# A change to a kernel

A Trainium2 kernel in raw Bass. Each change is traced through the code before it is run; then its result is given, and at the end why.

## The inputs

From the reference program:

~~~python
D_MODEL = 1024
BATCH = 1
SEQ = 256
DEPTH = 2
HEAD_DIM = 64
N_SB = 6
N_DSA = 6
N_IDX = 8
IDX_DIM = 64
TOPK_MAX = 256
N_HG = 4
HG_DK = 128
HG_DV = 64
D_FF = 4 * D_MODEL
ROPE_THETA = 500000.0
ROT_DIM = HEAD_DIM // 4
Q_BLOCK = 128
HG_CHUNK = 64
EPS = 1e-6
F_MIN = 1e-12
NEG = -1e30
W_SB = N_SB * HEAD_DIM
W_DSA = N_DSA * HEAD_DIM
W_HF = N_HG * HG_DK
W_HV = N_HG * HG_DV
IDX_SCALE = (IDX_DIM * N_IDX) ** -0.5
SPLITS = (W_SB, W_SB, W_SB,
          W_DSA, HEAD_DIM, HEAD_DIM,
          N_IDX * IDX_DIM, IDX_DIM, N_IDX,
          W_HF, W_HF, W_HV, W_HV,
          D_MODEL, D_MODEL, D_MODEL)
D_IN = sum(SPLITS)
DEPTH_2 = 1
MEM_LEN = 256
GRID_W = 64
NA_HEADS = D_MODEL // (2 * HEAD_DIM)
NA_WIN_ROWS = 8
NA_WIN_COLS = 16
DIL_PAIRS = ((128, 1), (512, 4), (2048, 16))
DIL_GROUPS = len(DIL_PAIRS)
DIL_HEADS_PER_GROUP = D_MODEL // (4 * HEAD_DIM)
DIL_HEADS = DIL_GROUPS * DIL_HEADS_PER_GROUP
DIL_BLOCK = 128
MEM_HEADS = 4
T5_BUCKETS = 32
T5_MAX_DIST = 1024
def setup_inputs(seed=0):
    out = dict(first_inputs(seed))
    for name, value in second_inputs(seed + 1).items():
        if name != "x":
            out[name + "_2"] = value
    return out
def setup_inputs(seed=0):
    import zlib
    import numpy as np
    out = dict(_drawn_inputs(seed))
    spreads = {}
    factors = {'norm_mix': 3.234,
     'qn_dsa': 5.829,
     'kn_dsa': 6.961,
     'hgrn_lb': 3.562,
     'hgrn_onorm': 4.469,
     'g_mix_2': 8.0,
     'qk_gain_2': 4.251,
     't5_table_2': 4.041,
     'g_mem_2': 8.0,
     'b_r1_2': 64.0,
     'b_r2_2': 34.768,
     'na_rpb_2': 4.558,
     'g_ffn_2': 8.0}
    for name, (base, spread) in spreads.items():
        noise = np.random.default_rng([zlib.crc32(name.encode()), seed]).standard_normal(out[name].shape)
        drawn = base * np.exp(spread * noise) if base else spread * noise
        out[name] = jnp.asarray(drawn.astype(out[name].dtype))
    for name, factor in factors.items():
        out[name] = (out[name] * factor).astype(out[name].dtype)
    return out
~~~

## The kernel

This version passes the check below. Parts that the changes do not touch are left out, as marked.

~~~python
import math
from contextlib import ExitStack
import numpy as np
import concourse.bass as bass
from concourse import mybir
F32 = mybir.dt.float32
U32 = mybir.dt.uint32
ALU = mybir.AluOpType
ACT = mybir.ActivationFunctionType
AX = mybir.AxisListType
P = 128
T = 256
NT = T // P
D = 1024
KD = D // P
DEPTH = 2
HD = 64
# ... lines 18 to 33 left out
D_FF = 4 * D
# ... lines 35 to 38 left out
N_EXP, N_GRP, EPG = 32, 4, 8
D_EXP = 512
DIL = ((128, 1), (512, 4), (2048, 16))
SLOTS = 4
# ... lines 43 to 54 stand in the diff
def projections(l):
# ... lines 56 to 113 left out
class Banks:
# ... lines 115 to 117 left out
        self.turn, self.long_turn = 0, 0
        self.at = {}
    def give(self, key, long=False, told=True):
# ... lines 121 to 127 left out
    def give_at(self, key, b, told=True):
        assert key not in self.at, key
        self.at[key] = (b, self.uses[b], self.fulls[b] if told else None)
        self.uses[b] += 1
        self.fulls[b] += told
    def bank(self, key):
        return self.at[key][0]
    def full(self, key):
        b, _, f = self.at[key]
        return self.full_sem[b], f + 1
    def freed(self, key):
        b, u, _ = self.at[key]
        return self.free_sem[b], u + 1
    def before(self, key):
        b, u, _ = self.at[key]
        return self.free_sem[b], u
def build(nc, a, out):
    ctx = ExitStack()
    with ctx:
        ctx.enter_context(nc.allow_non_contiguous_dma(reason="parameter columns of a few KiB"))
        def sb(name, shape, dt=F32):
            return ctx.enter_context(nc.sbuf_tensor(name, shape, dt))
        def sem(name):
            return ctx.enter_context(nc.semaphore(name))
# ... lines 152 to 163 stand in the diff
            def cut(self, *dims):
                n = math.prod(dims)
                v = self.tile[:, self.at:self.at + n]
                self.at += n
                assert self.at <= self.end, self.at
                if len(dims) == 2:
                    v = v.rearrange("p (a b) -> p a b", a=dims[0])
# ... lines 171 to 192 stand in the diff
        eps_c = s_(1)
        ss, sd, rs = s_(7, NT), s_(7, NT), s_(7, NT)
# ... lines 195 to 254 left out
        M.at = REGION - 4096
        a_sums = [M.cut(5, 2, P) for _ in range(2)]
        C = Cutter(region, REGION)
        xn2, aux = C.cut(NT, D), C.cut(NT, D)
        PP, kv = C.cut(NT, IN2), C.cut(NT, 512)
        PT = C.cut(24, T)
        na_bias = C.cut(NA_HEADS, 6, GRID)
        dil_bias = C.cut(12, 384)
        xn2_flat = xn2.rearrange("p i d -> p (i d)")
        aux_flat = aux.rearrange("p i d -> p (i d)")
        PT_flat = PT.rearrange("p c t -> p (c t)")
        hT_flat = hT[:, :, :].rearrange("p k t -> p (k t)")
# ... lines 267 to 269 left out
        squares = xn2_flat[:, 0:1536]
        gT_flat = gT.rearrange("p m t -> p (m t)")
        t5_onehot, t5_tab = gT_flat[0:32, 2048:3584], gT_flat[0:32, 5120:5132]
# ... lines 273 to 301 stand in the diff
        kv_dram = nc.dram_tensor("mem_kv_rows", [P, NT * 512], F32, kind="Internal").ap()
        na_dram = nc.dram_tensor("na_bias_rows", [GRID, NA_ROW], F32, kind="Internal").ap()
# ... lines 304 to 308 left out
        slot_full = [sem(f"slot{j}_full") for j in range(MSLOTS)]
        pool_slot_full = [sem(f"pool_slot{j}_full") for j in range(MSLOTS)]
        (x_late_loaded, first_half_loaded, down_chunk_used, consts_loaded, x_loaded, first_loaded, eps_set, act_step, dve_step, ss_ready, ffn_squared, ffn_summed,
         rs_ready, diag_ready, log1p_ready, exp_z_ready, sp_ready, sba_ready, head_sums, head_std, R_ready, sig_ready, f_ready,
         logf_ready, level_exponents, level_exps, level_ready, o_sums, o_std, og_ready, rel_used, rowmax_ready,
# ... lines 314 to 320 stand in the diff
             "logf_ready level_exponents level_exps level_ready o_sums o_std og_ready rel_used rowmax_ready "
             "exps_ready probs_ready probsT_used gates_ready mix_ready hid_ready lb_shifted lb_exps "
# ... lines 323 to 329 stand in the diff
        NCH = len(chunks)
# ... lines 331 to 345 left out
        bk = Banks(bank_full, bank_free)
# ... lines 347 to 437 left out
        for pair in range(KD):
# ... lines 439 to 481 left out
# ... lines 482 to 489 stand in the diff
        for q in range(QUADS):
# ... lines 491 to 493 left out
            for j in range(2):
                bk.give_at((2, "up", q, j), 2 + j)
                for c in range(3):
# ... lines 497 to 502 stand in the diff
            bk.give_at((2, "turn", q), 2)
# ... lines 504 to 527 left out
        N_MIX, N_MEM, N_MLP, N_P, N_FFN = (0, 3), 1, (2, 4), 5, 6
# ... lines 529 to 553 left out
        def load_expert(queue, q, ex):
# ... lines 555 to 558 left out
            queue.dma_start(dst, src).then_inc(slot_full[q], 16)
        def load_own_chunks(queue, own):
            for m in own:
                if m >= MSLOTS:
                    queue.wait_ge(*exp_last[m - MSLOTS])
                elif EXP_SLOT[m] < SLOTS:
                    queue.wait_ge(*last_use[NCH - SLOTS + (EXP_SLOT[m] - NCH) % SLOTS])
                else:
                    queue.wait_ge(*bk.freed((2, "pair", KD - 1)))
                load_chunk(queue, m)
# ... lines 569 to 575 stand in the diff
            sp.dma_start(slot(0)[:, 0:4, :], first[:, 0:4, :]).then_inc(first_half_loaded, 16)
            sp.dma_start(x[:, :, 512:1024], rows[:, :, 512:1024]).then_inc(x_late_loaded, 16)
            sp.dma_start(slot(0)[:, 4:8, :], first[:, 4:8, :]).then_inc(arrive[0][0], 16)
            for n, (_, l, name, r0, kt, c0, w) in enumerate(chunks):
# ... lines 580 to 586 stand in the diff
                s = slot(n)
                if name == "w_br":
                    k = 0
                    for part, kk in (("w_br_sb", 3), ("w_br_dsa", 3), ("w_br_hgrn", 2)):
                        src = a[part][l, :, c0:c0 + w].rearrange("(k p) n -> p k n", p=P)
                        sp.dma_start(s[:, k:k + kk, 0:w], src).then_inc(arrive[n][0], 16)
                        k += kk
                elif name == "w_down":
                    for h in range(2):
                        rows = slice(D_FF // 2 * h + r0, D_FF // 2 * h + r0 + 2 * P)
                        sp.dma_start(s[:, 4 * h:4 * h + 4, :].rearrange("p (t n) f -> p t (n f)", t=2),
                                     a[name][l, rows, :].rearrange("(t p) n -> p t n", p=P)).then_inc(arrive[n][0], 16)
                else:
                    src = a[name][l, r0:r0 + kt * P, c0:c0 + w].rearrange("(k p) n -> p k n", p=P)
                    sp.dma_start(s[:, 0:kt, 0:w], src).then_inc(arrive[n][0], 16)
# ... lines 602 to 622 left out
        def _(pool):
# ... lines 624 to 634 left out
            pool.dma_start(t5_dram, t5_row_dram.unsqueeze(1).broadcast_to([12, P, 512])).then_inc(t5_copied, 16)
            pool.dma_start(na_dram, a["na_rpb_2"].rearrange("l h r c -> l (h r c)").broadcast_to([GRID, NA_ROW])
                           ).then_inc(na_stored, 16)
            pool.wait_ge(na_stored, 16)
# ... lines 639 to 643 left out
            for r in range(2):
                for h in range(NA_HEADS):
                    src = bass.AP(tensor=na_dram.tensor, offset=(h * rows + 5 - r) * cols + 15,
                                  ap=[[NA_ROW - 1, GRID], [cols, 6], [1, GRID]])
                    pool.dma_start(na_bias[64 * r:64 * r + 64, h, :, :], src).then_inc(bias_loaded, 16)
# ... lines 649 to 656 stand in the diff
            load_own_chunks(pool, range(MSLOTS + 1, QUADS * QCH, 2))
# ... lines 658 to 660 left out
        def _(pe):
            mm, turn = nc.tensor.matmul, nc.tensor.transpose
            def bank_of(key):
                if bk.at[key][1]:
                    pe.wait_ge(*bk.before(key))
                return psum[bk.bank(key)]
            def full(ins, key):
                ins.then_inc(bank_full[bk.bank(key)], 1)
# ... lines 669 to 672 left out
            def wait_freed(keys):
                for k in keys:
                    pe.wait_ge(*bk.freed(k))
# ... lines 676 to 755 left out
            pe.wait_ge(first_loaded, 16)
            for l in range(DEPTH):
                if l == 0:
                    turn_half(0, 0)
# ... lines 760 to 766 stand in the diff
                            t = mm(b[:, i * P:(i + 1) * P], sbmask[:, P:2 * P], diag[:, i, :], start=True, stop=True)
# ... lines 768 to 970 left out
            for n, c in enumerate(P_ORDER):
# ... lines 972 to 977 left out
                if n in PT_BEHIND:
# ... lines 979 to 981 left out
                    for c2 in PT_BEHIND[n]:
                        b = bank_of((2, "pt", c2))
                        for j in range(2):
                            buf, col = tiles2[2 * c2 + j]
# ... lines 986 to 988 left out
            wait_freed([(2, "pt", c2) for c2 in range(12)])
# ... lines 990 to 992 left out
            wait_freed([(2, "pair", pr) for pr in range(KD)])
            for n in range(2):
                w = arrived((2, ("wo", n)))
                for i in range(NT):
                    if n and i:
# ... lines 998 to 1020 stand in the diff
                b = bank_of((2, "gateT"))
# ... lines 1022 to 1045 stand in the diff
                return wslot[EXP_SLOT[m % MSLOTS]].rearrange("p k n -> p (k n)")
            gather(0)
            for q in range(QUADS):
                for j in range(2):
                    b = bank_of((2, "up", q, j))
# ... lines 1051 to 1056 stand in the diff
                                t = mm(b[32 * e:32 * e + 32, :], xg[:, 2 * c + k, 32 * e:32 * e + 32], w[:, e, k, :],
                                       start=(c == 0 and k == 0), stop=(c == 3 and k == 1))
# ... lines 1059 to 1066 stand in the diff
                pe.wait_ge(*bk.freed((2, "up", q, 1)))
# ... lines 1068 to 1071 left out
                wait_freed([(2, "turn", q)])
                for c in range(4):
                    w = expert_chunk(QCH * q + 8 + c).rearrange("p (e n) -> p e n", e=4)
                    for n in range(2):
# ... lines 1076 to 1078 left out
                        if c == 3:
# ... lines 1080 to 1097 stand in the diff
                wait_freed([(2, "y", q) for q in range(4)])
# ... lines 1099 to 1104 left out
                pe.wait_ge(dense_hT, 4)
                for q in range(4):
                    i, n = q // 2, q % 2
                    t = mm(psum[4 + q][:, :], ident, x[:, i, 512 * n:512 * n + 512], start=True, stop=False)
                    if q >= 2:
                        t.then_inc(dense_step, 1)
                with pe.Fori(0, ROUNDS) as it:
                    for e in range(2):
# ... lines 1113 to 1125 left out
                        for k in range(4):
                            pe.wait_ge(aT_ready, it * 8 + (4 * e + k + 1))
                            for r in range(4):
                                i, n = r // 2, r % 2
# ... lines 1130 to 1135 stand in the diff
                t.then_inc(dense_step, 1)
        @block.scalar
        def _(act):
            A_ = nc.scalar.activation
            steps = [0]
            def link(ins):
                ins.then_inc(act_step, 1)
                steps[0] += 1
                act.wait_ge(act_step, steps[0])
            def read(key):
                act.wait_ge(*bk.full(key))
                return psum[bk.bank(key)]
            def free(ins, key):
                ins.then_inc(bank_free[bk.bank(key)], 1)
            def norm(n):
# ... lines 1151 to 1157 stand in the diff
                    free(A_(dst[:, 2 * j + 1, :], b[:, T:2 * T], ACT.Copy, scale=gain[:, 2 * j + 1:2 * j + 2]), (l, name, j))
# ... lines 1159 to 1164 left out
                else:
                    link(t)
                    A_(sd[:, n, :], ss[:, n, :], ACT.Sqrt, bias=eps_c, scale=1.0 / D).then_inc(ss_ready, 1)
            def seg_square(j):
                buf, col, nh, g, sc, c = segments[j]
# ... lines 1170 to 1314 left out
            act.wait_ge(rs_ready, N_P + 1)
            for n, c in enumerate(P_ORDER):
                if n % 2 == 0:
                    for i in range(NT):
                        free(A_(PP[:, i, 512 * c:512 * c + 512], read((2, "p", c, i))[:, :], ACT.Copy,
                                scale=rs[:, N_P, i:i + 1]), (2, "p", c, i))
# ... lines 1321 to 1323 left out
                        seg_sqrt(j)
# ... lines 1325 to 1331 stand in the diff
            def ffn_rows(j):
                b = read((2, "h2T", j))
                A_(dst[:, 2 * j, :], b[:, 0:T], ACT.Copy, scale=gain[:, 2 * j:2 * j + 1])
                free(A_(dst[:, 2 * j + 1, :], b[:, T:2 * T], ACT.Copy, scale=gain[:, 2 * j + 1:2 * j + 2]), (2, "h2T", j))
            for half in range(2):
# ... lines 1337 to 1365 stand in the diff
                free(A_(yslot[:, 0:512], read(key)[:, :], ACT.Copy), key)
            act.wait_ge(overflow_known, 1)
            more = act.value_load(overflow[0:1, 0:1], min_val=0, max_val=1)
# ... lines 1369 to 1376 stand in the diff
                            if m >= 2:
# ... lines 1378 to 1381 left out
                            A_(sgm[m % 2], psum[m][:, 0:T], ACT.Sigmoid).then_inc(sig2_ready, 1)
        @block.vector
        def _(dve):
            V = nc.vector
            steps = [0]
            def link(ins):
                ins.then_inc(dve_step, 1)
                steps[0] += 1
                dve.wait_ge(dve_step, steps[0])
            def read(key):
                dve.wait_ge(*bk.full(key))
                return psum[bk.bank(key)]
            def free(ins, key):
                ins.then_inc(bank_free[bk.bank(key)], 1)
            def own(key):
                dve.wait_ge(*bk.freed(key))
            def bc(ap, dims):
                return ap.broadcast_to([P] + dims)
            def norm(n):
# ... lines 1401 to 1407 stand in the diff
                    b = read((l, name, j))
# ... lines 1409 to 1423 left out
                else:
                    V.tensor_copy(sd[:, n, :], rs[:, n, :]).then_inc(rs_ready, 1)
            def seg_sum(j):
                buf, col, nh, g, sc, c = segments[j]
                w = nh * HD
                dve.wait_ge(seg_squared, j + 1)
                src = (squares if j else mem_squares)[:, 0:NT * w].rearrange("p (i h d) -> p i h d", i=NT, h=nh)
                V.tensor_reduce(seg_ss[:, :, 0:nh], src, AX.X, ALU.add).then_inc(seg_sums, 1)
            def seg_norm(j):
                buf, col, nh, g, sc, c = segments[j]
                dve.wait_ge(seg_std, j + 1)
                link(V.reciprocal(seg_r[:, :, 0:nh], seg_sd[:, :, 0:nh]))
                if sc != 1.0:
                    link(V.tensor_scalar(seg_r[:, :, 0:nh], seg_r[:, :, 0:nh], sc, None, ALU.mult))
# ... lines 1438 to 1446 stand in the diff
                U, w, p = at.first + u, T * len(at.duos[u][0]), at.prb[(at.first + u) % 3]
# ... lines 1448 to 1468 left out
                elif kind == "dn":
# ... lines 1470 to 1473 left out
                                            rsum[:, U % 3, hh:hh + 1], None, ALU.mult)
# ... lines 1475 to 1481 stand in the diff
# ... lines 1482 to 1762 left out
            for n, c in enumerate(P_ORDER):
# ... lines 1764 to 1771 left out
                if n == 5:
                    dve.wait_ge(bias_loaded, BIASES)
                    nb = na_bias.rearrange("p h m c -> p (h m) c")
                    link(V.tensor_tensor(nb, nb, bc(nawin.unsqueeze(1), [6 * NA_HEADS, GRID]), ALU.add))
# ... lines 1776 to 1782 stand in the diff
                for i in range(NT):
                    xs = x[:, i, 512 * n:512 * n + 512]
                    free(V.tensor_tensor(xs, read((2, "wo", n, i))[:, :], xs, ALU.add), (2, "wo", n, i))
                    if n and not i:
                        _, _, _, gain, dst, _ = norms[N_FFN]
# ... lines 1788 to 1790 left out
            _, _, _, gain, dst, _ = norms[N_FFN]
            def ffn_rows(j):
                b = read((2, "h2T", j))
# ... lines 1794 to 1808 stand in the diff
# ... lines 1809 to 1811 left out
            gl, fl = rl[:, :, 0:N_GRP], rl[:, :, N_GRP:36]
            gd, fd = bc(desc[:, N_EXP - N_GRP:].unsqueeze(1), [NT, N_GRP]), bc(desc.unsqueeze(1), [NT, N_EXP])
            def top(out_, vals, down, n, mxv, tmp):
# ... lines 1815 to 1817 left out
# ... lines 1818 to 1824 stand in the diff
                                    fl[:, i, :].rearrange("p (g e) -> p g e", g=N_GRP),
                                    bc(grp[3][:, i, :].unsqueeze(2), [N_GRP, EPG]), ALU.add)
            link(t)
            top(fine[1], fine[0], fd, N_EXP, one[1], fine[4])
# ... lines 1829 to 1836 stand in the diff
            link(V.tensor_tensor(one[5], one[5], one[6], ALU.mult))
# ... lines 1838 to 1843 left out
# ... lines 1844 to 1870 stand in the diff
                free(V.tensor_tensor(quad_hid, psum[bk.bank(key)][:, :], quad_hid, ALU.mult), key)
                own(key)
                if q == 0:
                    t = V.tensor_copy(gateT[0:N_EXP, :], read((2, "gateT"))[0:N_EXP, 0:T])
# ... lines 1875 to 1887 stand in the diff
            for r in range(4):
                i, n = r % 2, r // 2
                key, xs = (2, "y", 2 * i + n), x[:, i, 512 * n:512 * n + 512]
                dve.wait_ge(sums_done, r + 1)
                free(V.tensor_tensor(xs, psum[bk.bank(key)][:, :], xs, ALU.add), key)
# ... lines 1893 to 1898 stand in the diff
                        dve.wait_ge(dense_step, it * 2 + (e + 1))
# ... lines 1900 to 1910 left out
                dve.wait_ge(dense_step, N_EXP + 3)
                for q in range(4):
                    i, n = q // 2, q % 2
                    V.tensor_copy(x[:, i, 512 * n:512 * n + 512], psum[4 + q][:, :]).then_inc(dense_rows, 1)
def host_parameters(v):
    def col(w):
# ... lines 1917 to 1934 stand in the diff
        h = HG_CHUNK >> (lev - 1)
        cols.append(((p // (2 * h) == j // (2 * h)) & (p % (2 * h) < h) & (j % (2 * h) >= h)).astype(f))
    cols.append(np.eye(P, dtype=f))
# ... lines 1938 to 1940 left out
    for fn in (np.cos, np.sin):
        cols += [fn(ang[i * P:(i + 1) * P]).astype(f) for i in range(NT)]
# ... lines 1943 to 1950 stand in the diff
    large = 8 + (np.log(np.maximum(n, 1).astype(f) / f(8)) / f(math.log(1024 / 8)) * f(8)).astype(np.int32)
# ... lines 1952 to 1973 left out
~~~

## The check

Each version is built for the chip and then run in the instruction-level simulator with its race detector on. The run must end, and the outputs must be finite and agree with the reference within bounds. A version can fail by a data race, a semaphore race, a deadlock, NaN or inf, wrong values, a read of memory that it has not written, or a refusal by the build. The simulator fills memory that was never written with NaN and refuses most reads of bytes that still belong to an earlier tile.

## Change 1, to the kernel above

~~~diff
--- before.py
+++ after.py
@@ -43,12 +43,13 @@
 CAP = 32
 QUADS = N_EXP // 4
 QCH = 12
-MSLOTS = 8
-EXP_SLOT = (3, 0, 4, 5, 6, 7, 1, 2)
+MSLOTS = 10
+EXP_SLOT = (3, 0, 9, 4, 5, 6, 7, 8, 1, 2)
 RING = 6
 P_ORDER = (0, 1, 3, 4, 5, 7, 2, 6)
 PT_BEHIND = {5: range(0, 4), 6: range(4, 10), 7: range(10, 12)}
 PT_NEEDS = {5: 3, 6: 5, 7: 6}
+PT_GAIN = (0, 0, 1, 1, 2, 2, 2, 3, 3, 3, 4, 5)
 PROJ = (("d", 512, 2), ("iq", 512, 2), ("ik", 72, 2), ("kv", 512, 2), ("hi", 256, 2), ("hg", 256, 2), ("sv", 384, 2),
         ("hf", 512, 4), ("hq", 512, 4), ("sk", 384, 3), ("sq", 384, 3))
 FM = {n: (n, w - 1) for n, _, w in PROJ[-4:]}
@@ -152,12 +153,12 @@
         CW = a["c_main"].shape[1]
         FIRST = P + DEPTH * KD
         ring = sb("ring", [P, SLOTS, KD, 512])
-        cst = sb("cst", [P, CW])
         x = sb("x", [P, NT, D])
         hT = sb("hT", [P, KD, T])
         small = sb("small", [P, 512])
         REGION = 27584
-        region = sb("region", [P, REGION])
+        region = sb("region", [P, REGION + CW])
+        cst = region[:, REGION:REGION + CW]
         class Cutter:
             def __init__(self, tile, end, at=0):
                 self.tile, self.end, self.at = tile, end, at
@@ -171,22 +172,27 @@
                 elif len(dims) == 3:
                     v = v.rearrange("p (a b c) -> p a b c", a=dims[0], b=dims[1])
                 return v
-        c_ = Cutter(cst, CW).cut
-        ident = c_(P)
-        g_mix, g_mlp = c_(DEPTH, KD), c_(DEPTH, KD)
-        g_mix2, g_mem2, g_ffn2 = c_(KD), c_(KD), c_(KD)
+        CST = Cutter(region, REGION + CW, REGION)
+        c_ = CST.cut
         lbraw = c_(DEPTH, N_HG)
         qn, kn, onorm = c_(DEPTH, HD), c_(DEPTH, HD), c_(DEPTH, HD)
-        qkg = c_(6, HD)
-        rbias = c_(36)
-        wr = c_(KD, 36)
         negtri, negones = c_(P), c_(P)
-        sbmask, sbneg = c_(384), c_(384)
+        sbneg = c_(384)
         causal = c_(NT, T)
         hgmask = c_(8, P)
         scan0 = c_(T)
         cosT, sinT = c_(NT, 8), c_(NT, 8)
         nawin = c_(GRID)
+        at_live = CST.at
+        F0 = at_live - REGION
+        ident = c_(P)
+        g_mix, g_mlp = c_(DEPTH, KD), c_(DEPTH, KD)
+        g_mix2, g_mem2, g_ffn2 = c_(KD), c_(KD), c_(KD)
+        g_rows = c_(KD)
+        qkg = c_(6)
+        rbias = c_(36)
+        wr = c_(KD, 36)
+        sbmask = c_(384)
         desc = c_(N_EXP)
         slot_no = c_(CAP)
         s_ = Cutter(small, 512).cut
@@ -273,29 +279,30 @@
         t5_rows = gT_flat[0:4, 3584:5120]
         def oT2(c):
             return PP[:, c // 4, T * (c % 4):T * (c % 4) + T]
-        X = Cutter(region, 9216)
+        X = Cutter(region, REGION)
         xn3 = X.cut(NT, D)
-        at_pick = X.at
-        pick = X.cut(NT, N_EXP, CAP)
-        put = X.cut(QUADS, T)
-        at_put0 = X.at
-        put0 = hT_flat.rearrange("p (i e s) -> p i e s", i=NT, e=N_EXP)
         xg, yslot = X.cut(KD, P), X.cut(D)
         quad_hid, aTq = X.cut(512), X.cut(4, P)
-        X = Cutter(region, REGION, 9216)
-        wslot = [ring[:, j, :, :] for j in range(SLOTS)] + [X.cut(KD, 512) for _ in range(MSLOTS - SLOTS)]
+        pick = hT_flat[:, 0:256].rearrange("p (i s) -> p i s", i=NT)
+        put0 = hT_flat[:, 256:512].rearrange("p (i s) -> p i s", i=NT)
+        put = hT_flat[:, 512:768]
+        wslot = [ring[:, j, :, :] for j in range(SLOTS)]
+        X = Cutter(region, REGION, X.at)
+        at_six = X.at + 2 * 4096
+        wslot += [X.cut(KD, 512) for _ in range(5)]
+        wslot.append(Cutter(region, at_live, at_live - 4096).cut(KD, 512))
         rl = X.cut(NT, 36)
         grp = [X.cut(NT, N_GRP) for _ in range(6)]
         fine = [X.cut(NT, N_EXP) for _ in range(6)]
         one = [X.cut(NT, 1) for _ in range(12)]
         gateT = X.cut(T)
-        zeros = X.cut(P)
-        gain_row = X.cut(D)
-        S = Cutter(region, at_put0, at_pick)
+        assert X.at <= at_live - 4096
+        S = Cutter(region, at_six + 4096 + P, at_six)
         aT = [S.cut(4, T) for _ in range(2)]
         gate = [S.cut(T) for _ in range(2)]
         sgm = [S.cut(T) for _ in range(2)]
         hm = [S.cut(T) for _ in range(4)]
+        zeros = S.cut(P)
         overflow = sb("overflow", [1, 8], mybir.dt.int32)
         psum = [ctx.enter_context(nc.psum_tensor(f"bank{b}", [P, 512], F32)) for b in range(8)]
         NA_ROW = NA_HEADS * 15 * 31
@@ -314,7 +321,7 @@
          exps_ready, probs_ready, probsT_used, gates_ready, mix_ready, hid_ready, lb_shifted, lb_exps,
          mem_loaded, kv_stored, kv_loaded, dense_turned, dense_hT, t5_loaded, t5_masked, t5_stored, t5_copied, bias_loaded, seg_squared, seg_sums, seg_std, seg_normed,
          router_shifted, router_exps, gates_made, gateT_ready, gate_stored, aT_ready, sig2_ready,
-         dense_rows, out_stored, na_stored, zeros_set, gain_row_loaded, picks_made, pick_ready, put0_ready, h_rows_ready, overflow_known, experts_up, dense_step, expert_chunk_used, sums_done,
+         dense_rows, out_stored, na_stored, zeros_set, picks_made, pick_ready, put0_ready, h_rows_ready, overflow_known, experts_up, dense_step, expert_chunk_used, sums_done,
          sums_ready, neg_rs_ready, up_sums_ready, h_sums_ready, m1_copied) = [sem(n) for n in (
              "x_late_loaded first_half_loaded down_chunk_used consts_loaded x_loaded first_loaded eps_set act_step dve_step ss_ready ffn_squared ffn_summed "
              "rs_ready diag_ready log1p_ready exp_z_ready sp_ready sba_ready head_sums head_std R_ready sig_ready f_ready "
@@ -323,7 +330,7 @@
              "mem_loaded kv_stored kv_loaded dense_turned dense_hT t5_loaded t5_masked t5_stored t5_copied bias_loaded seg_squared seg_sums seg_std seg_normed "
              "router_shifted router_exps gates_made gateT_ready gate_stored aT_ready sig2_ready "
              "dense_rows out_stored na_stored zeros_set "
-             "gain_row_loaded picks_made pick_ready put0_ready h_rows_ready overflow_known experts_up dense_step expert_chunk_used sums_done "
+             "picks_made pick_ready put0_ready h_rows_ready overflow_known experts_up dense_step expert_chunk_used sums_done "
              "sums_ready neg_rs_ready up_sums_ready h_sums_ready m1_copied").split()]
         gate_row = [sem(f"gate_row{j}") for j in range(2)]
         chunks = chunks_of_layer(0) + chunks_of_layer(1) + chunks_of_block2()
@@ -482,8 +489,6 @@
         give_turns(2, "h2T", 1)
         bk.give((2, "rank"))
         bk.give_at((2, "gateT"), 7)
-        for j in range(4):
-            bk.give_at((2, "put", j), 4 + j)
         for r in range(4):
             bk.give_at((2, "y", r), 4 + r)
         exp_last, n_used = [], 0
@@ -497,6 +502,8 @@
                     n_used += 1
                     exp_last.append((expert_chunk_used, n_used))
                 exp_last.append(bk.full((2, "up", q, j)))
+                if j == 0:
+                    bk.give_at((2, "put", q), 0)
             if q + 1 < QUADS:
                 for n in range(2):
                     bk.give_at((2, "xg", q + 1, n), n)
@@ -569,7 +576,7 @@
         block = ctx.enter_context(nc.Block())
         @block.sync
         def _(sp):
-            sp.dma_start(cst[:, 0:FIRST], a["c_main"][:, 0:FIRST]).then_inc(first_loaded, 16)
+            sp.dma_start(cst[:, F0:F0 + FIRST], a["c_main"][:, F0:F0 + FIRST]).then_inc(first_loaded, 16)
             rows = a["x"].rearrange("b (i p) d -> p (b i) d", p=P)
             first = a["w_in"][0, :, COL["dq"]:COL["dq"] + 512].rearrange("(k p) n -> p k n", p=P)
             sp.dma_start(x[:, :, 0:512], rows[:, :, 0:512]).then_inc(x_loaded, 16)
@@ -580,7 +587,8 @@
                 if n == 0:
                     continue
                 if n == 2:
-                    sp.dma_start(cst[:, FIRST:], a["c_main"][:, FIRST:]).then_inc(consts_loaded, 16)
+                    sp.dma_start(cst[:, 0:F0], a["c_main"][:, 0:F0]).then_inc(consts_loaded, 16)
+                    sp.dma_start(cst[:, F0 + FIRST:], a["c_main"][:, F0 + FIRST:]).then_inc(consts_loaded, 16)
                     sp.dma_start(mem_rows, a["mem_2"].rearrange("b (i p) d -> p (b i) d", p=P)).then_inc(mem_loaded, 16)
                 if n >= SLOTS:
                     sp.wait_ge(*last_use[n - SLOTS])
@@ -649,8 +657,6 @@
             for h in range(12):
                 src = bass.AP(tensor=t5_dram.tensor, offset=h * P * 512 + 127, ap=[[511, P], [1, 384]])
                 pool.dma_start(dil_bias[:, h, :], src).then_inc(bias_loaded, 16)
-            pool.wait_ge(*bk.freed((2, "pair", KD - 1)))
-            pool.dma_start(gain_row, a["g_ffn_2"].broadcast_to([P, D])).then_inc(gain_row_loaded, 16)
             load_own_chunks(pool, range(1, MSLOTS, 2))
             pool.wait_ge(gateT_ready, 1)
             pool.dma_start(gate_dram, gateT[0:N_EXP, :]).then_inc(gate_stored, 16)
@@ -760,7 +766,7 @@
                 first_rows(N_MIX[l], [(l, "d", i) for i in range(NT)], arrived((l, "d")) if l else slot(0), raw_tile)
                 for name, cols, _ in projections(l)[1:7 if l == 0 else 6]:
                     if name == "hi":
-                        pe.wait_ge(consts_loaded, 16)
+                        pe.wait_ge(consts_loaded, 32)
                         pe.wait_ge(diag_ready, l + 1)
                         b = bank_of((l, "rsb"))
                         for i in range(NT):
@@ -998,23 +1004,29 @@
                         turn_half(N_FFN, 0)
                     token_major((2, "wo", n, i), w, oT2, i)
             turned(N_FFN, 0)
+            def spin(b, n):
+                for _ in range(n):
+                    mm(psum[b][:, :], ident, oT2_rows, start=True, stop=True)
+            oT2_rows = PP[:, 0, 0:512]
             for i in range(NT):
                 token_major((2, "router", i), wr, h_tile, i, (0,))
             turn_half(N_FFN, 1)
+            spin(7, 2)
             turned(N_FFN, 1)
             for i in range(NT):
                 token_major((2, "router", i), wr, h_tile, i, (1,))
             before, ones = sbmask[:, 0:P], sbmask[:, P:2 * P]
+            spin(7, 11)
             pe.wait_ge(picks_made, 1)
             b, chosen = bank_of((2, "rank")), fine[4]
+            mm(b[:, 64:96], ones, chosen[:, 0, :], start=True, stop=False)
+            mm(b[:, 64:96], ones, chosen[:, 1, :], start=False, stop=True)
             mm(b[:, 0:32], before, chosen[:, 0, :], start=True, stop=True)
             mm(b[:, 32:64], ones, chosen[:, 0, :], start=True, stop=False)
-            mm(b[:, 32:64], before, chosen[:, 1, :], start=False, stop=True)
-            mm(b[:, 64:96], ones, chosen[:, 0, :], start=True, stop=False)
-            t = mm(b[:, 64:96], ones, chosen[:, 1, :], start=False, stop=True)
+            t = mm(b[:, 32:64], before, chosen[:, 1, :], start=False, stop=True)
             full(t, (2, "rank"))
+            spin(7, 2)
             pe.wait_ge(h_rows_ready, 2)
-            picks = pick.rearrange("p i e s -> p i (e s)")
             xn3_rows = xn3.rearrange("p i (c m k) -> p i c k m", c=4, k=2)
             def turn_tables():
                 pe.wait_ge(gates_made, 1)
@@ -1022,24 +1034,21 @@
                 for i in range(NT):
                     t = turn(b[0:N_EXP, i * P:(i + 1) * P], fine[2][:, i, :], ident)
                 full(t, (2, "gateT"))
-                pe.wait_ge(put0_ready, 1)
-                rows = put0.rearrange("p i e s -> p i (e s)")
-                for j in range(4):
-                    b = bank_of((2, "put", j))
-                    for h in range(2):
-                        for i in range(NT):
-                            t = turn(b[:, T * h + P * i:T * h + P * i + P],
-                                     rows[:, i, P * (2 * j + h):P * (2 * j + h) + P], ident)
-                    full(t, (2, "put", j))
+            def turn_puts(q):
+                pe.wait_ge(put0_ready, q + 1)
+                b = bank_of((2, "put", q))
+                for i in range(NT):
+                    t = turn(b[:, P * i:P * i + P], put0[:, i, :], ident)
+                full(t, (2, "put", q))
             def gather(q):
-                pe.wait_ge(pick_ready, 1 if q < 2 else 2)
+                pe.wait_ge(pick_ready, q + 1)
                 for n in range(2):
                     key = (2, "xg", q, n)
                     b = bank_of(key)
                     for k in range(4):
                         for i in range(NT):
                             t = mm(b[:, P * k:P * k + P], xn3_rows[:, i, 2 * n + k // 2, k % 2, :],
-                                   picks[:, i, P * q:P * q + P], start=(i == 0), stop=(i == NT - 1))
+                                   pick[:, i, :], start=(i == 0), stop=(i == NT - 1))
                     full(t, key)
             def expert_chunk(m):
                 pe.wait_ge(*exp_arrive[m])
@@ -1051,6 +1060,9 @@
                     if j == 0:
                         wait_freed([(2, "xg", q, n) for n in range(2)])
                     for c in range(4):
+                        if q == QUADS - 1 and j == 1 and c:
+                            for _ in range(3):
+                                mm(psum[1][:, :], ident, xn3[:, 0, 0:512], start=True, stop=True)
                         w = expert_chunk(QCH * q + 4 * j + c).rearrange("p (e k n) -> p e k n", e=4, k=2)
                         for k in range(2):
                             for e in range(4):
@@ -1059,8 +1071,10 @@
                         if c < 3:
                             t.then_inc(expert_chunk_used, 1)
                     full(t, (2, "up", q, j))
-                    if q == 0 and j == 0:
-                        turn_tables()
+                    if j == 0:
+                        turn_puts(q)
+                        if q == 0:
+                            turn_tables()
                 if q + 1 < QUADS:
                     gather(q + 1)
                 b = bank_of((2, "turn", q))
@@ -1080,18 +1094,16 @@
                             full(t, (2, "eo", q, n))
                     if c < 3:
                         t.then_inc(expert_chunk_used, 1)
-                if q == 0:
-                    wait_freed([(2, "put", j) for j in range(4)])
+                wait_freed([(2, "put", q)])
                 for n in range(2):
                     pe.wait_ge(*bk.freed((2, "eo", q, n)))
                     for i in range(NT):
                         key = (2, "y", 2 * i + n)
                         b = bank_of(key) if q == 0 else psum[bk.bank(key)]
-                        t = mm(b[:, :], put[:, q, P * i:P * i + P], yslot[:, 512 * n:512 * n + 512],
+                        t = mm(b[:, :], put[:, P * i:P * i + P], yslot[:, 512 * n:512 * n + 512],
                                start=(q == 0), stop=(q == QUADS - 1))
                         if q == QUADS - 1:
                             t.then_inc(sums_done, 1)
-            pe.wait_ge(zeros_set, 1)
             pe.wait_ge(overflow_known, 1)
             more = pe.value_load(overflow[0:1, 0:1], min_val=0, max_val=1)
             with pe.If(more > 0):
@@ -1130,6 +1142,7 @@
                                 t = mm(psum[4 + r][:, :], aT[e][:, k, i * P:(i + 1) * P],
                                        w2[:, k, 512 * n:512 * n + 512], start=False, stop=False)
                         t.then_inc(dense_step, 1)
+                pe.wait_ge(zeros_set, 1)
                 for q in range(4):
                     i, n = q // 2, q % 2
                     t = mm(psum[4 + q][:, :], zeros, x[:, i, 512 * n:512 * n + 512], start=False, stop=True)
@@ -1151,7 +1164,7 @@
                 src, there, (l, name), gain, dst, junk = norms[n]
                 act.wait_ge(first_loaded, 16)
                 if n:
-                    act.wait_ge(consts_loaded, 16)
+                    act.wait_ge(consts_loaded, 32)
                 for j in ACT_TURNS[n]:
                     b = read((l, name, j))
                     A_(dst[:, 2 * j, :], b[:, 0:T], ACT.Copy, scale=gain[:, 2 * j:2 * j + 1])
@@ -1325,7 +1338,8 @@
                 for c2 in PT_BEHIND.get(n, ()):
                     if c2 % 2 == 0:
                         src = read((2, "pt", c2))[:, :].rearrange("p (j t) -> p j t", j=2)
-                        free(A_(PT[:, 2 * c2:2 * c2 + 2, :], src, ACT.Copy), (2, "pt", c2))
+                        gain = qkg[:, PT_GAIN[c2]:PT_GAIN[c2] + 1]
+                        free(A_(PT[:, 2 * c2:2 * c2 + 2, :], src, ACT.Copy, scale=gain), (2, "pt", c2))
             for kind, u in ATT2_STEPS:
                 attention(att2, kind, u)
             src, there, _, gain, dst, _ = norms[N_FFN]
@@ -1337,29 +1351,24 @@
                 for i in range(NT):
                     if half and i:
                         ffn_rows(0)
+                        A_(sd[:, N_FFN, 0:1], eps_c, ACT.Sqrt)
                     act.wait_ge(*there[half][i])
                     cs = slice(512 * half, 512 * half + 512)
                     A_(xn3[:, i, cs], src[:, i, cs], ACT.Square, accum_out=ss_ffn[:, i, half:half + 1]
                        ).then_inc(ffn_squared, 1)
-            ffn_rows(2)
             act.wait_ge(ffn_summed, 1)
             A_(sd[:, N_FFN, :], ss[:, N_FFN, :], ACT.Sqrt, bias=eps_c, scale=1.0 / D).then_inc(ss_ready, 1)
+            ffn_rows(2)
+            act.wait_ge(rs_ready, N_FFN + 1)
+            for i in range(NT):
+                A_(xn3[:, i, :], x[:, i, :], ACT.Copy, scale=rs[:, N_FFN, i:i + 1]).then_inc(h_rows_ready, 1)
             act.wait_ge(router_shifted, 1)
             A_(grp[1], grp[1], ACT.Exp)
             A_(one[4], one[4], ACT.Exp).then_inc(router_exps, 1)
-            def rows_of_quad(q):
-                key = (2, "xg", q, 0)
-                free(A_(xg[:, 0:4, :], read(key)[:, :].rearrange("p (k s) -> p k s", k=4), ACT.Copy), key)
-            rows_of_quad(0)
             for q in range(QUADS):
                 A_(quad_hid, read((2, "up", q, 0))[:, :], ACT.Sigmoid).then_inc(experts_up, 1)
-                if q == 0:
-                    for j in range(0, 4, 2):
-                        key = (2, "put", j)
-                        free(A_(put[:, 2 * j:2 * j + 2, :], read(key)[:, :].rearrange("p (e t) -> p e t", e=2), ACT.Copy),
-                             key)
-                if q + 1 < QUADS:
-                    rows_of_quad(q + 1)
+                key = (2, "put", q)
+                free(A_(put, read(key)[:, 0:T], ACT.Copy), key)
                 key = (2, "turn", q)
                 free(A_(aTq, read(key)[:, :].rearrange("p (k s) -> p k s", k=4), ACT.Copy), key)
                 key = (2, "eo", q, 0)
@@ -1369,8 +1378,9 @@
             with act.If(more > 0):
                 for j in range(4):
                     act.wait_ge(dense_turned, j + 1)
-                    A_(hT[:, 2 * j:2 * j + 2, :], psum[j][:, :].rearrange("p (k t) -> p k t", k=2), ACT.Copy
-                       ).then_inc(dense_hT, 1)
+                    for k in (2 * j, 2 * j + 1):
+                        t = A_(hT[:, k, :], psum[j][:, T * (k % 2):T * (k % 2) + T], ACT.Copy, scale=g_ffn2[:, k:k + 1])
+                    t.then_inc(dense_hT, 1)
                 with act.Fori(0, ROUNDS) as it:
                     for e in range(2):
                         for m in range(4):
@@ -1401,7 +1411,7 @@
                 src, there, (l, name), gain, dst, _ = norms[n]
                 dve.wait_ge(first_loaded, 16)
                 if n:
-                    dve.wait_ge(consts_loaded, 16)
+                    dve.wait_ge(consts_loaded, 32)
                 for j in range(4):
                     if j in ACT_TURNS[n]:
                         continue
@@ -1438,9 +1448,6 @@
                 v = buf[:, :, col:col + nh * HD].rearrange("p i (h d) -> p i h d", h=nh)
                 for i in range(NT):
                     t = V.tensor_tensor(v[:, i], v[:, i], bc(seg_r[:, i, 0:nh].unsqueeze(2), [nh, HD]), ALU.mult)
-                link(t)
-                for i in range(NT):
-                    t = V.tensor_tensor(v[:, i], v[:, i], bc(qkg[:, g, :].unsqueeze(1), [nh, HD]), ALU.mult)
                 t.then_inc(seg_normed, 1)
             def attention(at, kind, u):
                 segs, i, bias = at.duos[u]
@@ -1475,7 +1482,7 @@
                     t.then_inc(probs_ready, 1)
             V.memset(eps_c, EPS).then_inc(eps_set, 1)
             def lower_bounds():
-                dve.wait_ge(consts_loaded, 16)
+                dve.wait_ge(consts_loaded, 32)
                 link(V.tensor_tensor(lb_m, lbraw[:, 0, :], lbraw[:, 1, :], ALU.max))
                 for l in range(DEPTH):
                     t = V.tensor_tensor(lb_e[:, l, :], lbraw[:, l, :], lb_m, ALU.subtract)
@@ -1776,7 +1783,8 @@
                 for c2 in PT_BEHIND.get(n, ()):
                     if c2 % 2 == 1:
                         src = read((2, "pt", c2))[:, :].rearrange("p (j t) -> p j t", j=2)
-                        free(V.tensor_copy(PT[:, 2 * c2:2 * c2 + 2, :], src), (2, "pt", c2))
+                        gain = qkg[:, PT_GAIN[c2]:PT_GAIN[c2] + 1]
+                        free(V.tensor_scalar(PT[:, 2 * c2:2 * c2 + 2, :], src, gain, None, ALU.mult), (2, "pt", c2))
             for kind, u in ATT2_STEPS:
                 attention(att2, kind, u)
             for n in range(2):
@@ -1794,15 +1802,12 @@
                 V.tensor_scalar(dst[:, 2 * j, :], b[:, 0:T], gain[:, 2 * j:2 * j + 1], None, ALU.mult)
                 free(V.tensor_scalar(dst[:, 2 * j + 1, :], b[:, T:2 * T], gain[:, 2 * j + 1:2 * j + 2], None, ALU.mult),
                      (2, "h2T", j))
-            ffn_rows(3)
             dve.wait_ge(ffn_squared, 2 * NT)
             V.tensor_reduce(ss[:, N_FFN, :], ss_ffn, AX.X, ALU.add).then_inc(ffn_summed, 1)
             dve.wait_ge(ss_ready, N_FFN + 1)
-            link(V.reciprocal(rs[:, N_FFN, :], sd[:, N_FFN, :]))
-            dve.wait_ge(gain_row_loaded, 16)
-            for i in range(NT):
-                V.scalar_tensor_tensor(out=xn3[:, i, :], in0=x[:, i, :], scalar=rs[:, N_FFN, i:i + 1], in1=gain_row,
-                                       op0=ALU.mult, op1=ALU.mult).then_inc(h_rows_ready, 1)
+            V.reciprocal(rs[:, N_FFN, :], sd[:, N_FFN, :]).then_inc(rs_ready, 1)
+            ffn_rows(3)
+            dve.wait_ge(rs_ready, N_FFN + 1)
             for i in range(NT):
                 free(V.scalar_tensor_tensor(out=rl[:, i, :], in0=read((2, "router", i))[:, 0:36],
                                             scalar=rs[:, N_FFN, i:i + 1], in1=rbias, op0=ALU.mult, op1=ALU.add),
@@ -1818,7 +1823,6 @@
                 link(V.tensor_reduce(one[11], tmp, AX.X, ALU.max))
                 link(V.tensor_tensor(out_, tmp, bc(one[11], [NT, n]), ALU.is_equal))
             top(grp[0], gl, gd, N_GRP, one[0], grp[2])
-            link(V.tensor_tensor(grp[1], gl, bc(one[0], [NT, N_GRP]), ALU.subtract))
             link(V.tensor_scalar(grp[3], grp[0], -1.0, -NEG, ALU.add, ALU.mult))
             for i in range(NT):
                 t = V.tensor_tensor(fine[0][:, i, :].rearrange("p (g e) -> p g e", g=N_GRP),
@@ -1829,8 +1833,9 @@
             link(V.tensor_scalar(fine[2], fine[1], NEG * 10, None, ALU.mult))
             link(V.tensor_tensor(fine[2], fine[2], fine[0], ALU.add))
             top(fine[3], fine[2], fd, N_EXP, one[2], fine[4])
+            V.tensor_tensor(fine[4], fine[1], fine[3], ALU.add).then_inc(picks_made, 1)
+            V.tensor_tensor(grp[1], gl, bc(one[0], [NT, N_GRP]), ALU.subtract)
             V.tensor_tensor(one[4], one[2], one[1], ALU.subtract).then_inc(router_shifted, 1)
-            V.tensor_tensor(fine[4], fine[1], fine[3], ALU.add).then_inc(picks_made, 1)
             dve.wait_ge(router_exps, 1)
             link(V.tensor_reduce(one[5], grp[1], AX.X, ALU.add))
             link(V.tensor_scalar(one[6], one[4], 1.0, None, ALU.add))
@@ -1844,27 +1849,34 @@
             dve.wait_ge(picks_made, 1)
             link(V.scalar_tensor_tensor(out=fine[0], in0=rk[:, 0:64].rearrange("p (i e) -> p i e", i=NT), scalar=1.0,
                                         in1=fine[4], op0=ALU.add, op1=ALU.mult))
+            def picks_of_quad(q):
+                for i in range(NT):
+                    t = V.tensor_tensor(pick[:, i, :].rearrange("p (e s) -> p e s", e=4), bc(slot_no.unsqueeze(1), [4, CAP]),
+                                        bc(fine[0][:, i, 4 * q:4 * q + 4].unsqueeze(2), [4, CAP]), ALU.is_equal)
+                t.then_inc(pick_ready, 1)
+            def puts_of_quad(q):
+                dve.wait_ge(pick_ready, q + 1)
+                if q:
+                    dve.wait_ge(*bk.full((2, "put", q - 1)))
+                for i in range(NT):
+                    t = V.tensor_tensor(put0[:, i, :].rearrange("p (e s) -> p e s", e=4),
+                                        pick[:, i, :].rearrange("p (e s) -> p e s", e=4),
+                                        bc(fine[5][:, i, 4 * q:4 * q + 4].unsqueeze(2), [4, CAP]), ALU.mult)
+                t.then_inc(put0_ready, 1)
+            def rows_of_quad(q):
+                for n in range(2):
+                    key = (2, "xg", q, n)
+                    free(V.tensor_tensor(xg[:, 4 * n:4 * n + 4, :], read(key)[:, :].rearrange("p (k s) -> p k s", k=4),
+                                         bc(g_rows[:, 4 * n:4 * n + 4].unsqueeze(2), [4, P]), ALU.mult), key)
+            picks_of_quad(0)
             link(V.tensor_reduce(one[10][0:1, 0, :], rk[0:1, 64:96], AX.X, ALU.max))
             free(V.tensor_scalar(overflow[0:1, 0:1], one[10][0:1, 0, :], float(CAP), None, ALU.is_gt), (2, "rank"))
             own((2, "rank"))
             V.tensor_copy(overflow[0:1, 1:2], overflow[0:1, 0:1]).then_inc(overflow_known, 1)
-            link(V.tensor_scalar(fine[0], fine[0], -1.0, None, ALU.add))
-            for e0, e1 in ((0, 8), (8, N_EXP)):
-                for i in range(NT):
-                    t = V.tensor_tensor(pick[:, i, e0:e1], bc(slot_no.unsqueeze(1), [e1 - e0, CAP]),
-                                        bc(fine[0][:, i, e0:e1].unsqueeze(2), [e1 - e0, CAP]), ALU.is_equal)
-                t.then_inc(pick_ready, 1)
-            V.scalar_tensor_tensor(out=fine[2], in0=fine[0], scalar=float(CAP), in1=fine[5], op0=ALU.is_ge,
+            V.scalar_tensor_tensor(out=fine[2], in0=fine[0], scalar=float(CAP), in1=fine[5], op0=ALU.is_gt,
                                    op1=ALU.mult).then_inc(gates_made, 1)
-            V.memset(zeros, 0.0).then_inc(zeros_set, 1)
-            def rows_of_quad(q):
-                key = (2, "xg", q, 1)
-                free(V.tensor_copy(xg[:, 4:8, :], read(key)[:, :].rearrange("p (k s) -> p k s", k=4)), key)
+            puts_of_quad(0)
             rows_of_quad(0)
-            dve.wait_ge(pick_ready, 2)
-            for i in range(NT):
-                t = V.tensor_tensor(put0[:, i], pick[:, i], bc(fine[5][:, i, :].unsqueeze(2), [N_EXP, CAP]), ALU.mult)
-            t.then_inc(put0_ready, 1)
             for q in range(QUADS):
                 dve.wait_ge(experts_up, q + 1)
                 key = (2, "up", q, 0)
@@ -1875,13 +1887,12 @@
                     free(t, (2, "gateT"))
                     own((2, "gateT"))
                     V.tensor_copy(gateT[N_EXP:N_EXP + 1, 0:8], gateT[0:1, 0:8]).then_inc(gateT_ready, 1)
-                    for j in range(1, 4, 2):
-                        key = (2, "put", j)
-                        free(V.tensor_copy(put[:, 2 * j:2 * j + 2, :],
-                                           read(key)[:, :].rearrange("p (e t) -> p e t", e=2)), key)
+                if q + 1 < QUADS:
+                    picks_of_quad(q + 1)
                 key = (2, "up", q, 1)
                 free(V.tensor_tensor(quad_hid, read(key)[:, :], quad_hid, ALU.mult), key)
                 if q + 1 < QUADS:
+                    puts_of_quad(q + 1)
                     rows_of_quad(q + 1)
                 key = (2, "eo", q, 1)
                 free(V.tensor_copy(yslot[:, 512:1024], read(key)[:, :]), key)
@@ -1893,6 +1904,7 @@
             dve.wait_ge(overflow_known, 1)
             more = dve.value_load(overflow[0:1, 0:1], min_val=0, max_val=1)
             with dve.If(more > 0):
+                V.memset(zeros, 0.0).then_inc(zeros_set, 1)
                 with dve.Fori(0, ROUNDS) as it:
                     for e in range(2):
                         dve.wait_ge(gate_row[e], it * 16 + 16)
@@ -1917,18 +1929,21 @@
         return w.reshape(-1, P).T
     def row(w):
         return np.broadcast_to(w.reshape(1, -1), (P, w.size))
-    cols = [col(v["norm_mix"]), col(v["norm_mlp"]), col(v["g_mix_2"]), col(v["g_mem_2"]), col(v["g_ffn_2"]),
-            col(v["hgrn_lb"]), row(v["qn_dsa"]), row(v["kn_dsa"]), row(v["hgrn_onorm"]), row(v["qk_gain_2"]),
-            row(v["b_r1_2"]), row(v["b_r2_2"])]
+    dead = [col(v["hgrn_lb"]), row(v["qn_dsa"]), row(v["kn_dsa"]), row(v["hgrn_onorm"])]
     wr = np.concatenate([v["w_r1_2"][0], v["w_r2_2"][0]], axis=1)
-    return cols + [wr.reshape(KD, P, 36).transpose(1, 0, 2).reshape(P, KD * 36)]
+    g_rows = v["g_ffn_2"].reshape(4, P, 2).transpose(1, 0, 2).reshape(P, KD)
+    live = [col(v["norm_mix"]), col(v["norm_mlp"]), col(v["g_mix_2"]), col(v["g_mem_2"]), col(v["g_ffn_2"]), g_rows,
+            np.tile(v["qk_gain_2"].reshape(6, HD).T, (2, 1)), row(v["b_r1_2"]), row(v["b_r2_2"]),
+            wr.reshape(KD, P, 36).transpose(1, 0, 2).reshape(P, KD * 36)]
+    return dead, live
 def host_constants(v):
     p, j = np.arange(P)[:, None], np.arange(P)[None, :]
     f = np.float32
     past = (p < j).astype(f)
-    cols = [np.eye(P, dtype=f)] + host_parameters(v) + [-(p >= j).astype(f), -np.ones((P, P), f)]
+    cols, live = host_parameters(v)
+    cols += [-(p >= j).astype(f), -np.ones((P, P), f)]
     sbmask = np.concatenate([past, np.ones((P, P), f), past], axis=1)
-    cols += [sbmask, (sbmask - 1) * f(1e30)]
+    cols += [(sbmask - 1) * f(1e30)]
     t = np.arange(T)[None, :]
     cols += [(t <= p + P * i).astype(f) for i in range(NT)]
     for lev in range(1, 8):
@@ -1943,8 +1958,9 @@
     c, k = (np.arange(P) % GRID)[:, None], np.arange(GRID)[None, :]
     c0 = np.clip(c - 8, 0, GRID - 16)
     cols.append(np.where((k >= c0) & (k < c0 + 16), 0, NEG).astype(f))
+    cols += [np.eye(P, dtype=f)] + live + [sbmask]
     cols.append(np.broadcast_to((N_EXP - np.arange(N_EXP)).astype(f), (P, N_EXP)))
-    cols.append(np.broadcast_to(np.arange(CAP).astype(f), (P, CAP)))
+    cols.append(np.broadcast_to((1 + np.arange(CAP)).astype(f), (P, CAP)))
     main = np.ascontiguousarray(np.concatenate(cols, axis=1))
     delta = np.arange(512) - (T - 1)
     n = np.abs(delta)
~~~

### Trace

1. Hunks in order.
 - `MSLOTS` goes from 8 to 10, with a new `EXP_SLOT`, and `PT_GAIN` is added.
 - `cst` becomes the tail of `region`, ordered dead constants first, then live ones from `at_live`.
 - The block 2 tail of `region` is re-cut: `pick` and `put` move into `hT`, `wslot` starts at `X.at`, slot 9 covers dead constants, and `zeros` moves into `S`.
 - `gain_row` and its semaphore go.
 - `put` is per quad in bank 0.
 - Constants arrive by two DMAs, and the waits become 32.
 - The pool's wait on the last pair and its `gain_row` load are removed.
 - PE gains `spin` matmuls in banks 7 and 1, per-quad `turn_puts`, and `pick_ready` counted per quad.
 - ACT and DVE: gains move into the PT evacuation, `xn3` is made on ACT without gain, and `g_rows` is applied in `rows_of_quad`.
 - Host columns are reordered, and slot numbers start at 1.

2. Constants. Dead columns: lbraw 8, norms 384, negtri/negones 256, sbneg 384, causal 512, hgmask 1024, scan0 256, cos/sin 32, nawin 64, in all 2920 = `F0`. `at_live` = 27584 + 2920 = 30504. The first DMA takes `F0:F0 + FIRST`, with FIRST = 128 + 16 = 144: ident and `g_mix`. The remaining two DMAs cover 0:2920 and 3064 onward. Both add 16 to `consts_loaded`, and the printed waits ask 32, so only both together meet it. The host order, `dead`, triangles, masks, nawin, then `np.eye`, `live`, `sbmask`, follows the cuts.

3. Tail layout. `X` starts at 0: `xn3` 2048, `xg` to 3072, `yslot` to 4096, `quad_hid` to 4608, `aTq` to 5120. Five slots of 4096 columns follow: slot 4 is 5120..9216, slot 5 to 13312, slot 6 to 17408, slot 7 to 21504, slot 8 to 25600. Slot 9 is 26408..30504. `rl` 72 + `grp` 48 + `fine` 384 + `one` 24 + `gateT` 256 = 784 gives 26384, under 26408, so the assert holds. `S` needs 2048 + 512 + 512 + 1024 + 128 = 4224, exactly its limit.

4. What lived there earlier? `C` starts at 0: `xn2` 0..2048, `aux` 2048..4096, `PP` from 4096. `IN2`'s definition is left out, but `PP[:, i, 512 * c:512 * c + 512]` runs over eight chunks c = 0..7, so a row is at least 4096. With 4096 the sums are PP to 12288, kv to 13312, PT to 19456, na_bias to 22528, dil_bias to 27136, within REGION. A larger row has at most 224 spare columns.

5. `oT2(c)` returns `PP[:, c // 4, T * (c % 4):...]`. For c = 0..3 that is 4096..5120; for c = 4..7 it is 8192..9216. Slot 4, now 5120..9216, therefore contains oT2 chunks 4..7. The old slots began at 9216, precisely beyond them. Is the load into slot 4 held until the output projection has read them?

6. `EXP_SLOT[3]` is 4, and m = 3 belongs to `load_own_chunks(pool, range(1, MSLOTS, 2))`. For m = 3, `m >= MSLOTS` is false and `EXP_SLOT[m] < SLOTS` is false, so the wait is `queue.wait_ge(*bk.freed((2, "pair", KD - 1)))`. That is the same event PE takes in `wait_freed([(2, "pair", pr) for pr in range(KD)])` before `token_major((2, "wo", n, i), w, oT2, i)`. The pair release marks oT2 written, not read.

7. Could m = 1, earlier on the pool queue, supply the missing order? It uses slot 0 and waits on `last_use[NCH - SLOTS + (0 - NCH) % SLOTS]`. The chunk lists are left out. Counting from printed widths: 11 projections in one layer (with kv), 10 in the other; equal further chunks per layer (6 gates, 2 branches, 2 wo, 8 up, 8 down); then 8 P chunks and 2 wo. That is 83, or 3 modulo 4, putting the wo chunks in slots 1 and 2, and slots 3 and 0 under earlier P chunks. The order (3, 0, ..., 1, 2) fits: early-freed slots lead. So m = 1 is released before wo is done. This count is an inference from partly hidden lists.

8. Consequence: once the last pair is freed, pool issues a DMA into 5120..9216 while PE's wo matmuls read 8192..9216 for both n. No printed semaphore orders the two. The Trainium skill's DMA page makes the completion semaphore the ordering available to a kernel; here the issuing side never waits for the reader. It is a write-after-read race, and overwritten weights could also spoil `x`.

9. Other places. `pick`/`put0`/`put` in `hT`: the first `picks_of_quad(0)` follows `rank` full, which PE posts after the router matmuls; the PSUM page says matmuls complete in program order, so the `hT` reads are done. `picks_of_quad(q + 1)` follows `experts_up`, which follows `up` full, later than `gather(q)`. `puts_of_quad(q + 1)` waits full of `put` q. `put` is rewritten by ACT at q + 1 after `up` (q + 1, 0) is full, issued by PE after the y matmuls of q.

10. Bank 0: xg q, put q, xg q + 1. PE's `bank_of` waits for each release; ACT frees `put` right after the sigmoid, and DVE frees xg. No cycle appears: PE's up needs xg freed, and DVE's `puts_of_quad(0)` precedes `rows_of_quad(0)` without needing PE beyond rank.

11. Spins. `oT2_rows` is 4096..4608, the same bytes as `quad_hid`, first written by ACT after `up` (0, 0) is full, later in PE order. Bank 7's earlier holders are assigned in left-out lines. The spins into bank 1 run after xg (3, 1) is freed and before eo.

12. Values. `rank + 1` times chosen gives 0 for unchosen and 1..32 for slots, matching `1 + np.arange(CAP)`; overflow becomes `is_gt` 32. `g_rows` index d = 256c + 2m + k matches `(c m k)` and `reshape(4, P, 2)`. `zeros` is set only inside If and waited on only there.

13. Weighing: the arithmetic elsewhere is consistent; the unordered write of slot 4 over oT2 chunks 4..7 is met during the output projection, before any expert work. The forecast is that the detector reports a race between pool's expert load and PE's wo reads; the residual doubt is the hidden chunk order in step 7.

Verdict before the run: it fails with a data race (chance of passing: 14 in 100).

### Result

The version failed with a data race.

~~~text
RaceCondition: Single-core race (core 0)
READ(region) without proper synchronization with prior op WRITE(region) that updates pool_slot3_full to 16, but this READ only waited on pool_slot3_full >= 0. The prior op is SDMA packets on SWDGE queue 0 (qPoolDynamic) engines 0,1,2,3,4,5,6,7,8,9,10,11,12,13,14,15 (#37 on engine 0).
Prior Instruction I-460 :  PL DMACopy wait:S[bank7_free]>=11 out=[dt.float32@region_set+5120:[[31474, 128], [1024, 4], [1, 1024]]] in=[dt.float32@in_w1_2_set+393216:[[1024, 128], [524288, 4], [1, 1024]]] queue=qPoolDynamic mode=Copy oob_is_err=True cce_op=AluOpType.bypass single_packet=False ant_dge_precooked=False  update:S[pool_slot3_full]+=16
Current Instruction I-4650 :  PE Matmult out=[dt.float32@bank1_set:[[512, 128], [1, 512]]] in=[dt.float32@ring_set+6144:[[16384, 128], [1, 512]], dt.float32@region_set+8192:[[31474, 128], [1, 128]]] start_tensor_calc=False stop_tensor_calc=False tile_size=(128, 128) tile_position=(0, 0) 
~~~

## Trying a fix

Steps 5 to 8 found this fault: `pool_slot3_full` is m = 3, the DMA writes slot 4 from `region` column 5120, waiting only for `bank7_free` >= 11, the last pair's release. The PE read at 8192 is oT2 chunk 4 in the first wo product. One repair is to hold slot 4 until the last wo product is done.

~~~diff
--- before.py
+++ after.py
@@ -571,4 +571,6 @@
                 elif EXP_SLOT[m] < SLOTS:
                     queue.wait_ge(*last_use[NCH - SLOTS + (EXP_SLOT[m] - NCH) % SLOTS])
+                elif EXP_SLOT[m] == SLOTS:
+                    queue.wait_ge(*bk.full((2, "wo", 1, NT - 1)))
                 else:
                     queue.wait_ge(*bk.freed((2, "pair", KD - 1)))
~~~

The full count of `(2, "wo", 1, NT - 1)` comes after every PE read of oT2, and PE has by then waited for all pairs, so both reads and writes of 8192..9216 precede the DMA. The output projection needs no expert chunk, so no cycle is seen. No memory or semaphore count changes. The remaining risk is a second fault: the holders of bank 7 during the spins, or what slot 9 covers, likely sound but partly hidden. Chance of passing: 80 in 100.

The patched version passed the check.

The pass confirms that slot 4 was the reported fault; the patched version was not run on a chip. The patch cures the race and gives up overlap: the slot 4 load, and pool's later loads behind it, wait for the output projection. The forecast's "after every PE read of oT2" is false: the spins read `oT2_rows`, 4096..4608, afterwards, harmlessly below slot 4. That the full count ends the last product rests on the left-out `token_major`.

## Why change 1 failed

The deciding rule, from the Trainium skill's architecture overview, is that unsynchronised concurrent access to one memory is a hazard. Before the change, the same wait on the last pair was sound because the slots began at 9216, where oT2 ends. A chip could give wrong values, because expert weights can replace attention outputs before PE reads them. The version was not run on a chip.

The trace in hindsight. The forecast was right, decided by steps 5 and 6. Step 8 has one false phrase, "overwritten weights could also spoil `x`": the overwritten data are the attention outputs in `oT2`, and the expert weights overwrite them.

Step 7 rested on left-out chunk lists. The message does not confirm its count, 11 + 10 + 52 + 8 + 2 = 83, but agrees with it modulo 4: `ring_set+6144` lies in ring slot 1 (4096..8192), where that count puts the first wo chunk. Step 4's guess of 4096 for `IN2` is settled by the read at 8192.

The message says nothing about the places cleared in steps 9 to 12. The patched version leaves them as they were and passes, so the check found no second fault behind the first.

To carry over. When a buffer is moved onto other bytes, compare its range with every buffer that held those bytes before. Where the ranges overlap, check that the event which the new writer waits for follows the last read of the old contents as well as their last write.
